# A change to a kernel

A Trainium2 kernel in raw Bass. Each change is traced through the code before it is run; then its result is given, and at the end why.

## The inputs

From the reference program:

~~~python
D_MODEL = 1024
BATCH = 1
SEQ = 256
DEPTH = 2
N_MIXERS = 2
PLE_DIM = 256
FFN_HIDDEN = ((8 * D_MODEL // 3 + 255) // 256) * 256
DA_HEADS = 8
DA_HEAD_DIM = D_MODEL // (2 * DA_HEADS)
Q_BLOCK = 128
NA_HEADS = 16
NA_HEAD_DIM = D_MODEL // NA_HEADS
GRID_W = 64
NA_KR = 8
NA_KC = 16
NORM_EPS = 1e-6
SUBLN_EPS = 1e-5
N_HEADS = 16
HEAD_DIM = D_MODEL // N_HEADS
HD = N_HEADS * HEAD_DIM
D_FF = ((8 * D_MODEL + 3 * 256 - 1) // (3 * 256)) * 256
BLOCK_Q = 128
N_A = DEPTH // 2
N_B = DEPTH - N_A
EPS = 1e-6
_drawn_inputs = setup_inputs
def setup_inputs(seed=0):
    out = dict(first_inputs(seed))
    for name, value in second_inputs(seed + 1).items():
        if name != "x":
            out[name + "_2"] = value
    return out
def setup_inputs(seed=0):
    import zlib
    import numpy as np
    out = dict(_drawn_inputs(seed))
    spreads = {}
    factors = {'norm_ple': 5.791,
     'da_lambda_k1': 8.0,
     'da_lambda_q2': 8.0,
     'na_b_qkv': 3.836,
     'attn_norm_g_2': 2.789,
     'shared_norm_g_2': 3.397,
     'shared_b_f_2': 5.372,
     'shared_k_norm_g_2': 8.0,
     'fox_q_norm_g_2': 8.0,
     'ple_norm_g_2': 8.0}
    for name, (base, spread) in spreads.items():
        noise = np.random.default_rng([zlib.crc32(name.encode()), seed]).standard_normal(out[name].shape)
        drawn = base * np.exp(spread * noise) if base else spread * noise
        out[name] = __import__('jax').numpy.asarray(drawn.astype(out[name].dtype))
    for name, factor in factors.items():
        out[name] = (out[name] * factor).astype(out[name].dtype)
    return out
~~~

## The kernel

This version passes the check below. Parts that the changes do not touch are left out, as marked.

~~~python
from contextlib import ExitStack
import math
import concourse.bass as bass
from concourse import mybir
F32 = mybir.dt.float32
F32R = mybir.dt.float32r
BF16 = mybir.dt.bfloat16
ALU = mybir.AluOpType
ACT = mybir.ActivationFunctionType
AX_X = mybir.AxisListType.X
P = 128
S = 256
T = S // P
D = 1024
KB = D // P
F = 2816
GC_COLS = 256
NG = F // GC_COLS
PD = 256
HG = 4
L_DA, L_NA, L_SB, L_FX = range(4)
LAYERS = 4
SCALE = 0.125
LAM_INIT = 0.8 - 0.6 * math.exp(-0.3 * 0)
MASKED = -1e30
EPS = 1e-6
SUB_EPS = 1e-5
RING = 6
AHEAD = RING - 1
U_QKV = 0
QK_UNITS, V_UNITS = KB // 2, KB // 4
GROUP_UNITS = QK_UNITS + V_UNITS
U_WO = U_QKV + HG * GROUP_UNITS
U_GU0 = U_WO + KB
U_FFN = U_GU0 + 4
U_PROJ_A = U_FFN + 6 * (NG - 1)
U_DOWN_LAST = U_PROJ_A + 1
U_PROJ_B = U_DOWN_LAST + 2
U_GATE = U_PROJ_B + 1
UNITS = U_GATE + KB
G_WO, G_DOWN, G_GATE, GROUPS = 4, 5, 6, 7
def count(labels):
    return {x: n + 1 for n, x in enumerate(labels)}
STEPS = [["evacqk"], ["turnqk"], ["scores0", "evacv"], ["scores1", "post0"], ["post1", "turnp0"],
         ["pv0", "turnp1"], ["pv1"], ["turno"]]
STEPS_FX = [["evacqk"], [], ["turnqk", "evacv"], ["scores0"], ["scores1", "post0"], ["turnp0", "post1"],
            ["pv0", "turnp1"], ["pv1"], ["turno"]]
def steps(L, s):
    table = STEPS_FX if L == L_FX else STEPS
    found = []
    for j in range(HG):
        r = s - GROUP_UNITS * j - QK_UNITS
        if 0 <= r < len(table):
            found += [(name, j) for name in table[r]]
    return found
def first_things(s):
    return s % GROUP_UNITS == QK_UNITS if s < U_WO else s in (U_WO, U_GU0)
def keys(L, t):
    return P if L >= L_SB and t == 0 else S
def p_blocks(L, t):
    n = keys(L, t) // P
    if L == L_DA:
        return [(0, b, k) for b in range(2) for k in range(n)]
    return [(q, b, k) for q in range(2) for b in range(2) for k in range(n)]
def turn_events():
    ev = []
    for L in range(LAYERS):
        for s in range(UNITS):
            if s == 0:
                ev += [("x", L, 0, q) for q in range(4)]
            if L == L_FX and s == 1:
                ev.append(("flog", L))
            if L == L_FX and s == 3:
                ev.append(("flogT", L))
            if L == L_FX and s == 4:
                ev.append(("fcum", L))
            for name, j in steps(L, s):
                if name == "turnqk":
                    ev += [("qk", L, j, t) for t in range(T)]
                elif name.startswith("turnp"):
                    t = int(name[-1])
                    ev += [("p", L, j, t, n) for n in range(len(p_blocks(L, t)) // 4)]
                elif name.startswith("pv"):
                    ev.append(("pv", L, j, int(name[-1])))
                elif name == "turno":
                    ev.append(("o", L, j))
            if s == U_GU0:
                ev += [("x", L, 1, q) for q in range(4)]
            if s == U_GU0 + 2:
                ev.append(("side", L))
            if U_FFN <= s < U_PROJ_A and (s - U_FFN) % 6 == 1:
# ... lines 92 to 94 left out
            if s == U_GATE:
                ev += [("x", L, 2, q) for q in range(4)]
    return ev
EV_LIST = turn_events()
EV = {x: n for n, x in enumerate(EV_LIST)}
SPLIT = count([x for x in EV_LIST if x[0] in ("x", "o", "g", "side")])
NORMS = [(L, n) for L in range(2) for n in range(3)] + [(1, 3)] + [(L, n) for L in range(2, 4) for n in range(3)]
NORM = count(NORMS)
ATT = count([(L, j, t) for L in range(LAYERS) for j in range(HG) for t in range(T)])
SOFT = count([(L, j, t) for L in (L_DA, L_NA, L_FX) for j in range(HG) for t in range(T)])
GAIN_MIX, GAIN_FFN, GAIN_PLE = [0, 8, 48, 56], [16, 24, 64, 72], [32, 40, 80, 88]
GAIN_SHARED, GAIN_SUB, GAIN_K, GAIN_Q, GAIN_ROWS = 96, 104, 105, 106, 107
def halves(q):
    return q // 2, q % 2
# ... lines 109 to 128 left out
def build(nc, a, out):
    ctx = ExitStack()
    with ctx:
        def sb(name, shape, dt=F32):
            return ctx.enter_context(nc.sbuf_tensor(name, shape, dt))
        def ps(name, shape):
            return ctx.enter_context(nc.psum_tensor(name, shape, F32))
        def sem(name):
            return ctx.enter_context(nc.semaphore(name))
# ... lines 138 to 191 left out
        rpb_dram = nc.dram_tensor("rpb_scratch", (120, 2, 31), F32, kind="Internal").ap()
        nfc_dram = nc.dram_tensor("nfc_scratch", (16, S), F32, kind="Internal").ap()
# ... lines 194 to 227 left out
        def acc_wait(eng, L, g, b, last):
            if g < HG:
                done, own = 2 * g + b // 2 + 1, b % 2 == 0
            else:
                done, own = 2 * HG + 3 * (g - HG) + b + 1, b < 3
            if own:
                eng.wait_ge(acc_done, (2 * HG + 3 * (GROUPS - HG)) * L + done)
            else:
                eng.wait_ge(unit_done, UNITS * L + last + 1)
        def wait_out(eng, e):
            eng.wait_ge(turn_out[e % 2], e // 2 + 1)
        def rs(L, n, t):
            i = NORM[(L, n)] - 1
            return rstd[:, i, t:t + 1]
# ... lines 242 to 244 left out
        def gate_up(L):
            if L < 2:
                return a["ffn_w_gate"][L], a["ffn_w_up"][L], 0
            return a["ffn_w_gu_2"][L - 2], a["ffn_w_gu_2"][L - 2], F
# ... lines 249 to 254 left out
        def _(sp):
            def load(u, parts, turns=0):
                if not isinstance(turns, int) or u >= RING:
                    sp.wait_ge(lo_done, turns * 6 + (u - RING + 1))
                for dst, src, n in parts:
                    sp.dma_start(dst, src).then_inc(weights_in[u % RING], 16 * n)
            def rows(w, kb, c0, c1):
                return w[kb * P:(kb + 1) * P, c0:c1]
            def gu_parts(L, u, b, c0):
                gate, up, at = gate_up(L)
                dst = raw[:, u % RING, :].rearrange("p (k s c) -> p s k c", k=2, s=2)
                parts = []
                for sx, (w, off) in enumerate(((gate, 0), (up, at))):
                    src = w[2 * b * P:(2 * b + 2) * P, bass.ds(c0 + off, GC_COLS)]
                    parts.append((dst[:, sx], src.rearrange("(k p) c -> p k c", p=P), 1))
                return parts
# ... lines 271 to 298 left out
                def proj_parts(u, half):
                    dst = raw[:, u % RING, :].rearrange("p (k c) -> p k c", k=2)
                    return [(dst, proj_w[L][:, half * 512:half * 512 + 512].rearrange("(k p) c -> p k c", p=P), 2)]
# ... lines 302 to 318 left out
        def _(pool):
            links = [0]
            def link(ins):
                links[0] += 1
                ins.then_inc(pool_link, 1)
                pool.wait_ge(pool_link, links[0])
# ... lines 325 to 361 left out
            def rms(dst, src, n, width, eps, ready):
                link(pool.tensor_scalar(dst, src, 1.0 / width, eps, ALU.mult, ALU.add))
                pool.tensor_tensor(dst, dst, powm[:, 0:n], ALU.pow).then_inc(ready, 1)
            def norm(L, n):
                i = NORM[(L, n)] - 1
                pool.wait_ge(ss_ready, 2 * (i + 1))
                rms(rstd[:, i, :], ss[:, i, :], 2, D, EPS, rstd_ready)
            def load_side(L):
                if L:
                    pool.wait_ge(turned, EV[("side", L - 1)] + 1)
                pool.dma_start(side[:, :, :], side_x[L].rearrange("(t p) c -> p t c", p=P)).then_inc(side_in, 16)
            def forget_bias(j):
                src = bias[:, 1, j, :].rearrange("p (x c) -> p x c", c=S)
                dst = bias[:, 0, j, :].rearrange("p (x c) -> p x c", c=S)
                m = incl[:, :].unsqueeze(1).to_broadcast([P, 4, P])
                pool.tensor_tensor(dst[:, :, 0:P], src[:, :, 0:P], m, ALU.add)
                pool.tensor_tensor(src[:, :, P:S], src[:, :, P:S], m, ALU.add).then_inc(bias_ready, 1)
            def load_nab(j):
                src = a["na_b_qkv"].rearrange("a (s c) -> a s c", s=3)[:, :, j * 256:j * 256 + 256]
                pool.dma_start(nab[:, j % 2, :].rearrange("p (s c) -> p s c", s=3),
                               src.to_broadcast([P, 3, 256])).then_inc(nab_in[j % 2], 16)
            for L in range(LAYERS):
                load_side(L)
                norm(L, 0)
                if L == L_FX:
                    pool.wait_ge(nfc_ready, 1)
                    pool.dma_start(nfc_dram[:, :], nfcT).then_inc(nfc_store, 16)
# ... lines 389 to 391 left out
                        .then_inc(nfc_load, 16)
                    pool.wait_ge(nfc_load, 16)
                    forget_bias(0)
                for s in range(U_GU0):
                    if L == L_NA and s < U_WO and s % GROUP_UNITS == 0:
                        j = s // GROUP_UNITS
                        if j >= 2:
                            pool.wait_ge(bank_out[3], GROUPS * L + j - 1)
                        load_nab(j)
                    for name, j in steps(L, s):
                        if L == L_FX and name == "evacqk":
                            for t in range(T):
                                pool.wait_ge(sh_ready, 2 * j + t + 1)
                                rms(r_h[:, t, :], ss_h[:, t, :], 8, 64, EPS, rh_ready)
                            if j + 1 < HG:
                                forget_bias(j + 1)
                        if L == L_DA and name.startswith("pv"):
                            t = int(name[-1])
                            pool.wait_ge(so_ready, 2 * j + t + 1)
                            rms(r_o[:, t, :], ss_o[:, t, :], 2, 128, SUB_EPS, ro_ready)
                norm(L, 1)
                if L == L_DA:
                    pool.wait_ge(rpb_store, 16)
                    pool.wait_ge(z_ready, ATT[(L_DA, HG - 1, T - 1)])
                    for t in range(T):
                        for r2 in range(2):
                            for j in range(HG):
                                for x in range(4):
                                    par, blk = x // 2, x % 2
# ... lines 421 to 436 left out
        def _(act):
            links = [0]
            def link(ins):
                links[0] += 1
                ins.then_inc(act_link, 1)
                act.wait_ge(act_link, links[0])
# ... lines 443 to 466 left out
            def split(u, parts, turns=0):
                act.wait_ge(weights_in[u % RING], turns * 32 + 32 * (u // RING + 1))
                if not isinstance(turns, int) or u >= RING:
                    act.wait_ge(unit_done, turns * 6 + (u - RING + 1))
                for c0, c1, g in parts:
                    scale = 1.0 if g is None else gain[:, g:g + 1]
                    ins = act.activation(whi[:, u % RING, c0:c1], raw[:, u % RING, c0:c1], ACT.Copy, scale=scale)
                ins.then_inc(hi_done, 1)
            def split_ahead(L, s):
                u = UNITS * L + s + AHEAD
                if u < LAYERS * UNITS:
                    split(u, unit_parts(u // UNITS, u % UNITS))
            def norm(L, n):
                i = NORM[(L, n)] - 1
                for t in range(T):
                    if 2 * i + t:
                        act.wait_ge(ss_ready, 2 * i + t)
                    act.activation(junk[:, :], h[:, t, :], ACT.Square, accum_out=ss[:, i, t:t + 1])\
                        .then_inc(ss_ready, 1)
            def turn_x(L, n):
                for q in range(4):
                    hf, t = halves(q)
                    e = EV[("x", L, n, q)]
                    act.wait_ge(turned, e + 1)
                    act.activation(xhi[:, 4 * hf:4 * hf + 4, t * P:(t + 1) * P],
                                   tb[e % 2][:, :].rearrange("p (k c) -> p k c", k=4), ACT.Copy).then_inc(turn_hi, 1)
                norm(L, n)
            def attention(L, name, j):
                t = int(name[-1]) if name[-1] in "01" else 0
                B = j % 2
                kk = keys(L, t)
                zt = z[:, t, :].rearrange("p (x c) -> p x c", c=S)[:, :, 0:kk]
                if name == "evacqk":
                    if L == L_NA:
                        return
                    act.wait_ge(rstd_ready, NORM[(L, 0)])
                    for t in range(T):
                        acc_wait(act, L, j, t, GROUP_UNITS * j + QK_UNITS - 1)
                        act.activation(qkv[:, B, t, 0:512], acc[t][:, :], ACT.Copy, scale=rs(L, 0, t))\
                            .then_inc(bank_out[t], 1)
                    if L == L_FX:
                        for t in range(T):
                            act.wait_ge(bank_out[t], GROUPS * L + j + 1)
                            act.activation(nab[:, t, 0:512], qkv[:, B, t, 0:512], ACT.Square).then_inc(sq_ready, 1)
                elif name == "turnqk":
                    for t in range(T):
                        e = EV[("qk", L, j, t)]
                        act.wait_ge(turned, e + 1)
                        src = tb[e % 2][:, :].rearrange("p (k c) -> p k c", k=4)
                        dst = qkT[:, :, t * P:(t + 1) * P]
                        if L == L_FX:
                            act.activation(dst[:, 0:2], src[:, 0:2], ACT.Copy, scale=gain[:, GAIN_Q:GAIN_Q + 1])
                            ins = act.activation(dst[:, 2:4], src[:, 2:4], ACT.Copy,
                                                 scale=gain[:, GAIN_K:GAIN_K + 1])
                        else:
                            ins = act.activation(dst, src, ACT.Copy)
                        ins.then_inc(turn_out[e % 2], 1)
                elif name.startswith("scores"):
                    if L == L_SB:
                        act.wait_ge(z_ready, ATT[(L, j, t)])
                        tmp = aT[:, t, :].rearrange("p (x c) -> p x c", c=S)[:, :, 0:kk]
                        act.activation(tmp, zt, ACT.Sigmoid, scale=-1.0)
                        act.activation(zt, zt, ACT.Sigmoid).then_inc(sp_ready, 1)
                    else:
                        if L == L_FX:
                            act.wait_ge(mx_ready, 2 * j + t + 1)
                        else:
# ... lines 534 to 537 left out
                        ins.then_inc(e_ready, 1)
                elif name.startswith("turnp"):
                    e = EV[("p", L, j, t, 0)]
                    act.wait_ge(turned, e + 1)
                    act.activation(aT[:, t, 0:512], tb[e % 2][:, :], ACT.Copy).then_inc(turn_out[e % 2], 1)
                elif name.startswith("pv"):
                    e = EV[("pv", L, j, t)]
                    if L == L_DA:
                        act.wait_ge(turned, e + 1)
                        for x in range(2):
                            ins = act.activation(aT[:, t, x * P:(x + 1) * P], tb[e % 2][:, x * P:(x + 1) * P], ACT.Square,
                                                 accum_out=ss_o[:, t, x:x + 1])
                        ins.then_inc(so_ready, 1)
                    if L == L_SB:
                        act.wait_ge(turned, e + 1)
                        act.activation(o[:, t, :], tb[e % 2][:, 0:256], ACT.Copy).then_inc(turn_out[e % 2], 1)
                elif name == "turno":
                    e = EV[("o", L, j)]
                    act.wait_ge(turned, e + 1)
                    act.activation(ohi[:, 2 * j:2 * j + 2, :], tb[e % 2][:, :].rearrange("p (k c) -> p k c", k=2),
                                   ACT.Copy).then_inc(turn_hi, 1)
            def hidden_sig(L, t, g):
                act.activation(aT[:, 0, t * 256:t * 256 + 256], sc[:, t, 0:256], ACT.Sigmoid, scale=rs(L, 1, t))\
                    .then_inc(sig_done, 1)
            act.wait_ge(gains_ready, 1)
            for u in range(AHEAD):
                split(u, unit_parts(0, u))
            for L in range(LAYERS):
                base = UNITS * L
                for s in range(U_FFN):
                    if s == 0:
                        turn_x(L, 0)
                    if s == U_GU0:
                        turn_x(L, 1)
                    if not first_things(s):
                        split_ahead(L, s)
                    for name, j in steps(L, s):
                        attention(L, name, j)
                    if L == L_DA and s == 0:
                        act.wait_ge(gains_ready, 2)
                    if L == L_DA and s == 2:
                        act.wait_ge(lam_dot, 2)
                        act.activation(lam[:, 2:4], lam[:, 0:2], ACT.Exp).then_inc(lam_exp, 1)
                    if L == L_SB and s == 2:
                        act.wait_ge(wf_g, 1)
                        act.activation(wfhi[:, :, :], wfg[:, :, :], ACT.Copy).then_inc(wf_hi, 1)
                    if L == L_FX and s == 2:
                        wait_out(act, EV[("flog", L)])
                        link(act.activation(f2[:, :, :], f[:, :, :], ACT.Abs))
                        link(act.activation(f2[:, :, :], f2[:, :, :], ACT.Exp, scale=-1.0))
                        act.activation(f2[:, :, :], f2[:, :, :], ACT.Ln, bias=1.0).then_inc(f_sp, 1)
                    if s == U_GU0 + 2:
                        e = EV[("side", L)]
                        act.wait_ge(turned, e + 1)
                        act.activation(phi[:, :, :], tb[e % 2][:, :].rearrange("p (k c) -> p k c", k=2), ACT.Copy)\
                            .then_inc(turn_hi, 1)
                    if first_things(s):
                        split_ahead(L, s)
                g0 = 13 * L
                act.wait_ge(rstd_ready, NORM[(L, 1)])
                act.wait_ge(gu_done, g0 + 1)
                hidden_sig(L, 0, 0)
                act.wait_ge(unit_done, base + U_GU0 + 4)
                hidden_sig(L, 1, 0)
                def ffn_body(i, peeled):
                    for b in range(6):
                        if b == 1:
                            for t in range(T):
                                e = EV[("g", L, 0, t)]
                                act.wait_ge(turned, i * 2 + (e + 1))
                                act.activation(ghi[:, :, t * P:(t + 1) * P],
                                               tb[e % 2][:, 0:256].rearrange("p (k c) -> p k c", k=2),
                                               ACT.Copy).then_inc(turn_hi, 1)
                        if b == 4:
                            act.wait_ge(gu_done, i + (g0 + 2))
                            hidden_sig(L, 0, i)
                            act.wait_ge(unit_done, i * 6 + (base + U_FFN + 4))
                            hidden_sig(L, 1, i)
                        if peeled:
                            split_ahead(L, U_FFN + 6 * i + b)
                        else:
                            u = base + U_FFN + b + AHEAD
                            split(u, unit_parts(L, U_FFN + b + AHEAD), i)
                with act.Fori(0, NG - 2) as i:
# ... lines 622 to 654 left out
        def _(dve):
            links = [0]
            def link(ins):
                links[0] += 1
                ins.then_inc(dve_link, 1)
                dve.wait_ge(dve_link, links[0])
            def split(u, parts, turns=0):
                dve.wait_ge(hi_done, turns * 6 + (u + 1))
                for c0, c1, g in parts:
                    w, hi, lo = (x[:, u % RING, c0:c1] for x in (raw, whi, wlo))
                    if g is None:
                        ins = dve.tensor_tensor(lo, w, hi.bitcast(F32), ALU.subtract)
                    else:
                        ins = dve.scalar_tensor_tensor(out=lo, in0=w, scalar=gain[:, g:g + 1],
                                                       in1=hi.bitcast(F32), op0=ALU.mult, op1=ALU.subtract)
                ins.then_inc(lo_done, 1)
            def split_ahead(L, s):
                u = UNITS * L + s + AHEAD
                if u < LAYERS * UNITS:
                    split(u, unit_parts(u // UNITS, u % UNITS))
            def lo_half(label, lo, hi, src, e, turns=0, per=0):
                dve.wait_ge(turn_hi, turns * per + SPLIT[label])
                dve.tensor_tensor(lo, src, hi.bitcast(F32), ALU.subtract).then_inc(turn_out[e % 2], 1)
            def turn_x(L, n):
                for q in range(4):
                    hf, t = halves(q)
                    e = EV[("x", L, n, q)]
                    at = (slice(None), slice(4 * hf, 4 * hf + 4), slice(t * P, (t + 1) * P))
                    lo_half(("x", L, n, q), xlo[at], xhi[at],
                            tb[e % 2][:, :].rearrange("p (k c) -> p k c", k=4), e)
            def add_to_h(L, g, last):
                for q in range(4):
                    hf, t = halves(q)
                    acc_wait(dve, L, g, q, last)
                    hq = h[:, t, hf * 512:hf * 512 + 512]
                    dve.tensor_tensor(hq, acc[q][:, :], hq, ALU.add).then_inc(bank_out[q], 1)
            def scores(L, j, t):
                kk = keys(L, t)
                zt = z[:, t, :].rearrange("p (x c) -> p x c", c=S)[:, :, 0:kk]
# ... lines 694 to 696 left out
                elif L in (L_NA, L_SB):
                    dve.wait_ge(bias_ready, HG + T)
                elif L == L_FX:
                    dve.wait_ge(bias_ready, HG + T + j + 1)
                dve.wait_ge(scores_done, ATT[(L, j, t)])
                if L == L_SB:
# ... lines 703 to 743 left out
            def attention(L, name, j):
                t = int(name[-1]) if name[-1] in "01" else 0
                B = j % 2
                if name in ("evacqk", "evacv"):
                    dve.wait_ge(rstd_ready, NORM[(L, 0)])
                    half, c0, c1 = (0, 0, 512) if name == "evacqk" else (1, 512, 768)
                    if L == L_NA:
                        dve.wait_ge(nab_in[B], 16 * (j // 2 + 1))
                        for t in range(T):
                            b = 2 * half + t
                            acc_wait(dve, L, j, b, GROUP_UNITS * j + (GROUP_UNITS if half else QK_UNITS) - 1)
                            dve.scalar_tensor_tensor(out=qkv[:, B, t, c0:c1], in0=acc[b][:, 0:c1 - c0],
                                                     scalar=rs(L, 0, t), in1=nab[:, B, c0:c1], op0=ALU.mult,
                                                     op1=ALU.add).then_inc(bank_out[b], 1)
                    elif half:
                        for t in range(T):
                            acc_wait(dve, L, j, 2 + t, GROUP_UNITS * (j + 1) - 1)
                            dve.tensor_scalar(qkv[:, B, t, c0:c1], acc[2 + t][:, 0:256], rs(L, 0, t), None,
                                              ALU.mult).then_inc(bank_out[2 + t], 1)
                    if L == L_FX and not half:
                        for t in range(T):
                            dve.wait_ge(sq_ready, 2 * j + t + 1)
                            dve.tensor_reduce(ss_h[:, t, :], nab[:, t, 0:512].rearrange("p (x c) -> p x c", c=64),
                                              AX_X, ALU.add).then_inc(sh_ready, 1)
                elif name == "turnqk" and L == L_FX:
                        for t in range(T):
                            dve.wait_ge(rh_ready, 2 * j + t + 1)
                            x = qkv[:, B, t, 0:512].rearrange("p (x c) -> p x c", c=64)
                            dve.tensor_tensor(x, x, r_h[:, t, :].unsqueeze(2).to_broadcast([P, 8, 64]), ALU.mult)\
                                .then_inc(qk_ready, 1)
                elif name == "scores0":
                    scores(L, j, 0)
                elif name == "scores1":
                    scores(L, j, 1)
                elif name.startswith("post"):
                    after_exp(L, j, t)
                elif name.startswith("turnp"):
                    if ("p", L, j, t, 1) in EV:
                        e = EV[("p", L, j, t, 1)]
                        dve.wait_ge(turned, e + 1)
                        dve.tensor_copy(aT[:, t, 512:1024], tb[e % 2][:, :]).then_inc(turn_out[e % 2], 1)
                elif name.startswith("pv"):
                    e = EV[("pv", L, j, t)]
                    src = tb[e % 2]
                    if L == L_DA:
                        dve.wait_ge(ro_ready, 2 * j + t + 1)
                        dve.tensor_tensor(o[:, t, :].rearrange("p (x c) -> p x c", x=2),
# ... lines 791 to 804 left out
            def hidden(L, wait_base, turns=0, per=0):
                for t in range(T):
                    sg = aT[:, 0, t * 256:t * 256 + 256]
                    dve.wait_ge(sig_done, turns * per + (wait_base + t + 1))
                    dve.scalar_tensor_tensor(out=sg, in0=sc[:, t, 256:512], scalar=rs(L, 1, t), in1=sg,
                                             op0=ALU.mult, op1=ALU.mult).then_inc(gmid, 1)
                for t in range(T):
                    sg = aT[:, 0, t * 256:t * 256 + 256]
                    dve.wait_ge(gmid, turns * per + (wait_base + t + 1))
                    dve.scalar_tensor_tensor(out=aT[:, 1, t * 256:t * 256 + 256], in0=sc[:, t, 0:256],
                                             scalar=rs(L, 1, t), in1=sg, op0=ALU.mult, op1=ALU.mult)\
                        .then_inc(gu_out, 1)
# ... lines 817 to 826 left out
            dve.wait_ge(gains_ready, 2)
            for u in range(1, AHEAD):
                split(u, unit_parts(0, u))
            for L in range(LAYERS):
                base = UNITS * L
                for s in range(U_FFN):
                    if s == 0:
                        turn_x(L, 0)
                    if s == U_GU0:
                        add_to_h(L, G_WO, U_GU0 - 1)
                        turn_x(L, 1)
                    if not first_things(s):
                        split_ahead(L, s)
                    for name, j in steps(L, s):
                        attention(L, name, j)
                    if L == L_DA and s == 1:
                        dve.wait_ge(misc_in, 16 * 7)
                        for i in range(2):
                            dve.tensor_tensor_reduce(out=lam_in[:, 2 * i, :], in0=lam_in[:, 2 * i, :],
                                                     in1=lam_in[:, 2 * i + 1, :], scale=1.0, scalar=0.0,
                                                     op0=ALU.mult, op1=ALU.add, accum_out=lam[:, i:i + 1])\
                                .then_inc(lam_dot, 1)
                    if L == L_DA and s == 3:
                        dve.wait_ge(lam_exp, 1)
                        link(dve.tensor_tensor(lam[:, 0:1], lam[:, 3:4], lam[:, 2:3], ALU.subtract))
                        link(dve.tensor_scalar(lam[:, 1:2], lam[:, 0:1], -LAM_INIT, None, ALU.add))
                    if L == L_SB and s == 1:
                        dst = wfg[:, :, :].rearrange("p k (j q b) -> p q (k j) b", q=2, b=2)
                        src = wf[:, :, :].rearrange("p k (j b q) -> p q (k j) b", q=2, b=2)
# ... lines 856 to 860 left out
                        ins.then_inc(wf_g, 1)
                    if L == L_SB and s == 3:
                        dve.wait_ge(wf_hi, 1)
                        dve.tensor_tensor(wflo[:, :, :], wfg[:, :, :], wfhi[:, :, :].bitcast(F32), ALU.subtract)\
                            .then_inc(wf_ready, 1)
                    if L == L_FX and s == 1:
# ... lines 867 to 876 left out
                        ins.then_inc(turn_out[e % 2], 1)
                    if L == L_FX and s == 2:
                        dve.wait_ge(f_sp, 1)
                        link(dve.tensor_scalar(f[:, :, :], f[:, :, :], 0.0, 1.0 / SCALE, ALU.min, ALU.mult))
                        dve.scalar_tensor_tensor(out=f2[:, :, :], in0=f2[:, :, :], scalar=1.0 / SCALE,
                                                 in1=f[:, :, :], op0=ALU.mult, op1=ALU.subtract).then_inc(f_ready, 1)
                    if L == L_FX and s == 3:
                        e = EV[("flogT", L)]
                        dve.wait_ge(turned, e + 1)
# ... lines 886 to 888 left out
                        dve.tensor_tensor_scan(nfcT, ones_sb[0:16, 0:1].to_broadcast([16, S]), fT, 0.0, ALU.mult, ALU.add)\
                            .then_inc(nfc_ready, 1)
                    if L == L_FX and s == 4:
                        e = EV[("fcum", L)]
                        dve.wait_ge(turned, e + 1)
                        ins = dve.tensor_scalar(nfc[:, :, :], tb[e % 2][:, 0:32].rearrange("p (t c) -> p t c", t=T),
                                                SCALE, None, ALU.mult)
                        ins.then_inc(turn_out[e % 2], 1)
                        wait_out(dve, e)
                    if s == U_GU0 + 2:
                        e = EV[("side", L)]
                        lo_half(("side", L), plo[:, :, :], phi[:, :, :],
                                tb[e % 2][:, :].rearrange("p (k c) -> p k c", k=2), e)
                    if first_things(s):
                        split_ahead(L, s)
                dve.wait_ge(rstd_ready, NORM[(L, 1)])
                hidden(L, 2 * NG * L)
                def ffn_body(i, peeled):
                    for b in range(6):
                        if b == 1:
                            for t in range(T):
                                e = EV[("g", L, 0, t)]
                                at = (slice(None), slice(None), slice(t * P, (t + 1) * P))
                                lo_half(("g", L, 0, t), glo[at], ghi[at],
                                        tb[e % 2][:, 0:256].rearrange("p (k c) -> p k c", k=2), e, i, 2)
                        if b == 4:
                            hidden(L, 2 * NG * L + 2, i, 2)
                        if peeled:
                            split_ahead(L, U_FFN + 6 * i + b)
                        else:
                            split(base + U_FFN + b + AHEAD, unit_parts(L, U_FFN + b + AHEAD), i)
                with dve.Fori(0, NG - 2) as i:
                    ffn_body(i, False)
                ffn_body(NG - 2, True)
                for s in range(U_PROJ_A, UNITS):
                    if s == U_PROJ_A:
                        for t in range(T):
                            e = EV[("g", L, NG - 1, t)]
                            at = (slice(None), slice(None), slice(t * P, (t + 1) * P))
                            lo_half(("g", L, NG - 1, t), glo[at], ghi[at],
                                    tb[e % 2][:, 0:256].rearrange("p (k c) -> p k c", k=2), e)
# ... lines 930 to 956 left out
        def _(pe):
            def use(e, turns=0):
                if e >= 2:
                    pe.wait_ge(turn_out[e % 2], turns + e // 2)
            def ready(u, turns=0):
                pe.wait_ge(lo_done, turns * 6 + (u + 1))
            def three(dst, xh, xl, wh, wl, first, last):
                pe.matmul(dst, xh, wh, start=first, stop=False)
                pe.matmul(dst, xh, wl, start=False, stop=False)
                return pe.matmul(dst, xl, wh, start=False, stop=last)
# ... lines 967 to 996 left out
            def gu_unit(L, s, b, turns=0):
                u = UNITS * L + s
                ready(u, turns)
                for t in range(T):
                    if b == 0:
                        if s == U_GU0:
                            pe.wait_ge(z_ready, ATT[(L, HG - 1, T - 1)])
                        else:
                            pe.wait_ge(gu_out, turns * 2 + (2 * NG * L + t + 1))
# ... lines 1006 to 1028 left out
            def turn(e, blocks, width=P):
                for n, src in enumerate(blocks):
                    rows, cols = src.shape[0], src.shape[1]
                    ins = pe.transpose(tb[e % 2][0:cols, n * rows:(n + 1) * rows], src, ident[0:rows, 0:rows])
                ins.then_inc(turned, 1)
            def turn_x(L, n, h_ready):
                for q in range(4):
                    hf, t = halves(q)
                    e = EV[("x", L, n, q)]
                    use(e)
                    h_ready(q)
                    turn(e, [h[:, t, (4 * hf + k) * P:(4 * hf + k + 1) * P] for k in range(4)])
            def attention(L, name, j):
                t = int(name[-1]) if name[-1] in "01" else 0
                B = j % 2
                if name == "turnqk":
                    for t in range(T):
                        e = EV[("qk", L, j, t)]
                        use(e)
                        if L == L_FX:
                            pe.wait_ge(qk_ready, 2 * j + t + 1)
                        else:
                            pe.wait_ge(bank_out[t], GROUPS * L + j + 1)
                        turn(e, [qkv[:, B, t, k * P:(k + 1) * P] for k in range(4)])
                elif name.startswith("scores"):
                    for tt in range(T):
                        wait_out(pe, EV[("qk", L, j, tt)])
                    n = ATT[(L, j, t)] - 1
                    if n:
                        pe.wait_ge(z_ready, n)
                    if L and j == 0 and t == 0:
                        pe.wait_ge(proj_out, 4 * L)
                    kk = keys(L, t)
                    for q in range(2):
                        for b in range(2):
                            ins = pe.matmul(sc[:, q, b * S:b * S + kk], qkT[64 * q:64 * q + 64, b, t * P:(t + 1) * P],
                                            qkT[64 * q:64 * q + 64, 2 + b, 0:kk], start=True, stop=True)
                    ins.then_inc(scores_done, 1)
                elif name.startswith("turnp"):
                    if L == L_DA:
                        pe.wait_ge(a_ready, 2 * j + t + 1)
                    elif L == L_SB:
                        pe.wait_ge(arg_ready, 2 * j + t + 1)
                    else:
                        pe.wait_ge(e_ready, SOFT[(L, j, t)])
                    blocks = p_blocks(L, t)
                    for n in range(len(blocks) // 4):
                        e = EV[("p", L, j, t, n)]
                        use(e)
                        turn(e, [z[:, t, q * 512 + b * 256 + k * P:q * 512 + b * 256 + (k + 1) * P]
                                 for q, b, k in blocks[4 * n:4 * n + 4]])
                elif name.startswith("pv"):
                    e = EV[("pv", L, j, t)]
                    use(e)
                    blocks = p_blocks(L, t)
                    for n in range(len(blocks) // 4):
                        wait_out(pe, EV[("p", L, j, t, n)])
                    nk = keys(L, t) // P
                    for kt in range(nk):
                        pe.wait_ge(bank_out[2 + kt], GROUPS * L + j + 1)
                    for n, (q, b, k) in enumerate(blocks):
                        w = P if L == L_DA else 64
                        c = b * P + (0 if L == L_DA else 64 * q)
                        ins = pe.matmul(tb[e % 2][:, c:c + w], aT[:, t, n * P:(n + 1) * P],
                                        qkv[:, B, k, 512 + c:512 + c + w], start=(k == 0), stop=(k == nk - 1))
                    ins.then_inc(turned, 1)
                elif name == "turno":
                    e = EV[("o", L, j)]
                    use(e)
                    for t in range(T):
                        wait_out(pe, EV[("pv", L, j, t)])
                    turn(e, [o[:, t, k * P:(k + 1) * P] for k in range(2) for t in range(T)])
            def turn_g(L, g, wait, turns=0):
                for t in range(T):
                    e = EV[("g", L, g, t)]
                    use(e, turns)
                    pe.wait_ge(gu_out, turns * 2 + (wait + t + 1))
                    turn(e, [aT[:, 1, t * 256 + k * P:t * 256 + (k + 1) * P] for k in range(2)])
            def down_unit(L, s, b, g, first, last, turns=0):
                if b == 0:
                    for t in range(T):
                        e = EV[("g", L, g, t)]
                        pe.wait_ge(turn_out[e % 2], turns + (e // 2 + 1))
                wide_unit(L, s, b, ghi, glo, first, last, G_DOWN, [(0, 512), (512, 1024)], turns)
# ... lines 1113 to 1119 left out
            for L in range(LAYERS):
                def h_start(q):
                    if L == 0:
                        pe.wait_ge(x_in, 32)
                    elif L == 2:
                        pe.wait_ge(fin_ready, q + 1)
                    else:
                        pe.wait_ge(bank_out[q], GROUPS * L)
                for s in range(U_FFN):
                    if s == 0:
                        turn_x(L, 0, h_start)
                    if s == U_GU0:
                        turn_x(L, 1, lambda q: pe.wait_ge(bank_out[q], GROUPS * L + G_WO + 1))
                    if L == L_FX and s == 1:
                        e = EV[("flog", L)]
                        use(e)
# ... lines 1136 to 1143 left out
                        ins.then_inc(turned, 1)
                    if L == L_FX and s == 3:
                        e = EV[("flogT", L)]
                        use(e)
                        pe.wait_ge(f_ready, 1)
                        turn(e, [f2[:, t, :] for t in range(T)])
                    if L == L_FX and s == 4:
                        e = EV[("fcum", L)]
                        use(e)
                        pe.wait_ge(nfc_ready, 1)
                        turn(e, [nfcT[:, t * P:(t + 1) * P] for t in range(T)])
                    for name, j in steps(L, s):
                        attention(L, name, j)
                    if s == U_GU0 + 2:
                        e = EV[("side", L)]
                        use(e)
                        pe.wait_ge(side_in, 16 * (L + 1))
                        turn(e, [side[:, t, k * P:(k + 1) * P] for k in range(2) for t in range(T)])
                    if s < U_WO:
                        if s in (0, 2):
                            for q in range(2):
                                wait_out(pe, EV[("x", L, 0, q + s)])
                        qkv_unit(L, s)
                    elif s < U_GU0:
                        kb = s - U_WO
                        wait_out(pe, EV[("o", L, kb // 2)])
                        wide_unit(L, s, kb, ohi, olo, kb == 0, kb == KB - 1, G_WO, [(0, 512), (512, 1024)])
                    else:
                        if s in (U_GU0, U_GU0 + 2):
                            for q in range(2):
                                wait_out(pe, EV[("x", L, 1, q + (2 if s > U_GU0 else 0))])
                        gu_unit(L, s, s - U_GU0)
                def ffn_body(i, first):
                    for b in range(4):
                        if b == 1:
                            turn_g(L, 0, 2 * NG * L, i)
                        gu_unit(L, U_FFN + b, b, i)
                    for b in range(2):
                        down_unit(L, U_FFN + 4 + b, b, 0, first and b == 0, False, i)
# ... lines 1183 to 1196 left out
_INS = ['x', 'p', 'norm_mix', 'norm_ffn', 'norm_ple', 'norm_final', 'da_w_qkv', 'da_w_o', 'da_lambda_q1',
# ... lines 1198 to 1202 left out
def kernel(**inputs):
# ... lines 1204 to 1209 left out
    for name in _INS:
        x = _np.ascontiguousarray(inputs[name])
        arrays[f"in_{name}"] = x
        args[name] = nc.dram_tensor(f"in_{name}", x.shape, _mybir.dt.from_np(x.dtype), kind="ExternalInput").ap()
    out = nc.dram_tensor("out", (1, S, D), _mybir.dt.float32, kind="ExternalOutput").ap()
# ... lines 1215 to 1218 left out
~~~

## The check

Each version is built for the chip and then run in the instruction-level simulator with its race detector on. The run must end, and the outputs must be finite and agree with the reference within bounds. A version can fail by a data race, a semaphore race, a deadlock, NaN or inf, wrong values, a read of memory that it has not written, or a refusal by the build. The simulator fills memory that was never written with NaN and refuses most reads of bytes that still belong to an earlier tile. The race detector takes semaphore waits and drains, with what follows from them, as order. Queue order serves between TensorE's matmuls and transposes, except in the row-tile case below; on another engine it does not order a compute instruction's write after an earlier compute instruction's read, whatever the distance. It also counts as data races, when nothing orders them, two engines on one PSUM bank and 32-partition quadrant, reads included; two matmuls from different row tiles of one tiling mode into one bank and quadrant; and two Pool instructions in which different Q7 cores both read or both write the same 16 partitions, the cores being counted from each operand's start partition. A wait on an engine's compute instruction covers its earlier compute instructions. Most reads of SBUF or PSUM bytes last written under another tensor's name are refused, padding included.

## Change 1, to the kernel above

~~~diff
--- before.py
+++ after.py
@@ -26,7 +26,7 @@
 EPS = 1e-6
 SUB_EPS = 1e-5
 RING = 6
-AHEAD = RING - 1
+AHEAD = RING - 2
 U_QKV = 0
 QK_UNITS, V_UNITS = KB // 2, KB // 4
 GROUP_UNITS = QK_UNITS + V_UNITS
@@ -41,20 +41,43 @@
 G_WO, G_DOWN, G_GATE, GROUPS = 4, 5, 6, 7
 def count(labels):
     return {x: n + 1 for n, x in enumerate(labels)}
-STEPS = [["evacqk"], ["turnqk"], ["scores0", "evacv"], ["scores1", "post0"], ["post1", "turnp0"],
-         ["pv0", "turnp1"], ["pv1"], ["turno"]]
-STEPS_FX = [["evacqk"], [], ["turnqk", "evacv"], ["scores0"], ["scores1", "post0"], ["turnp0", "post1"],
-            ["pv0", "turnp1"], ["pv1"], ["turno"]]
-def steps(L, s):
-    table = STEPS_FX if L == L_FX else STEPS
+PE_STEPS = {
+    L_DA: [["evacqk"], ["turnqk"], ["scores0"], ["scores1"], [], ["turnp0"], ["pv0", "turnp1"], ["pv1"], ["turno"]],
+    L_NA: [["evacqk"], ["turnqk"], ["scores0"], ["scores1"], ["turnp0"], ["pv0", "turnp1"], ["pv1"], ["turno"]],
+    L_SB: [["evacqk"], ["turnqk"], ["scores0"], ["scores1"], [], ["turnp0"], ["pv0", "turnp1"], ["pv1"], ["turno"]],
+    L_FX: [["evacqk"], [], ["turnqk"], ["scores0"], ["scores1"], ["turnp0"], ["pv0", "turnp1"], ["pv1"], ["turno"]],
+}
+ACT_STEPS = {
+    L_DA: [["evacqk"], ["turnqk"], [], ["exp0"], ["exp1"], ["turnp0"], ["|", "pv0", "turnp1"], ["pv1"], ["turno"]],
+    L_NA: [["evacqk"], ["turnqk"], [], ["exp0"], ["turnp0", "exp1"], ["|", "turnp1"], [], ["turno"]],
+    L_SB: [["evacqk"], ["turnqk"], [], ["exp0"], ["exp1"], ["turnp0"], ["|", "pv0", "turnp1"], ["pv1"], ["turno"]],
+    L_FX: [["evacqk"], [], ["turnqk"], [], ["exp0"], ["turnp0", "exp1"], ["|", "turnp1"], [], ["turno"]],
+}
+DVE_STEPS = {
+    L_DA: [["|"], ["|"], ["evacv", "scores0"], ["scores1"], ["post0"], ["post1"], ["|", "turnp1", "pv0"], ["pv1"],
+           ["turno"]],
+    L_NA: [["evacqk"], ["|"], ["evacv", "scores0"], ["scores1"], ["turnp0", "post0"],
+           ["pv0", "|", "turnp1", "post1"], ["pv1"], ["turno"]],
+    L_SB: [["|"], ["|"], ["evacv", "scores0"], ["scores1"], ["post0"], ["post1", "turnp0"], ["|", "turnp1", "pv0"],
+           ["pv1"], ["turno"]],
+    L_FX: [["evacqk"], ["headnorm"], ["evacv"], ["scores0"], ["scores1"], ["turnp0", "post0"],
+           ["pv0", "|", "turnp1", "post1"], ["pv1"], ["turno"]],
+}
+def steps(tables, L, s):
     found = []
     for j in range(HG):
         r = s - GROUP_UNITS * j - QK_UNITS
-        if 0 <= r < len(table):
-            found += [(name, j) for name in table[r]]
+        if 0 <= r < len(tables[L]):
+            found += [(name, j) for name in tables[L][r]]
     return found
-def first_things(s):
-    return s % GROUP_UNITS == QK_UNITS if s < U_WO else s in (U_WO, U_GU0)
+def around_split(tables, L, s):
+    before, after = [], []
+    for j in range(HG):
+        names = [x for x, g in steps(tables, L, s) if g == j]
+        at = names.index("|") if "|" in names else len(names)
+        before += [(x, j) for x in names[:at]]
+        after += [(x, j) for x in names[at + 1:]]
+    return before, after
 def keys(L, t):
     return P if L >= L_SB and t == 0 else S
 def p_blocks(L, t):
@@ -74,7 +97,7 @@
                 ev.append(("flogT", L))
             if L == L_FX and s == 4:
                 ev.append(("fcum", L))
-            for name, j in steps(L, s):
+            for name, j in steps(PE_STEPS, L, s):
                 if name == "turnqk":
                     ev += [("qk", L, j, t) for t in range(T)]
                 elif name.startswith("turnp"):
@@ -398,7 +421,7 @@
                         if j >= 2:
                             pool.wait_ge(bank_out[3], GROUPS * L + j - 1)
                         load_nab(j)
-                    for name, j in steps(L, s):
+                    for name, j in steps(PE_STEPS, L, s):
                         if L == L_FX and name == "evacqk":
                             for t in range(T):
                                 pool.wait_ge(sh_ready, 2 * j + t + 1)
@@ -521,7 +544,7 @@
                         else:
                             ins = act.activation(dst, src, ACT.Copy)
                         ins.then_inc(turn_out[e % 2], 1)
-                elif name.startswith("scores"):
+                elif name.startswith("exp"):
                     if L == L_SB:
                         act.wait_ge(z_ready, ATT[(L, j, t)])
                         tmp = aT[:, t, :].rearrange("p (x c) -> p x c", c=S)[:, :, 0:kk]
@@ -569,9 +592,11 @@
                         turn_x(L, 0)
                     if s == U_GU0:
                         turn_x(L, 1)
-                    if not first_things(s):
-                        split_ahead(L, s)
-                    for name, j in steps(L, s):
+                    before, after = around_split(ACT_STEPS, L, s)
+                    for name, j in before:
+                        attention(L, name, j)
+                    split_ahead(L, s)
+                    for name, j in after:
                         attention(L, name, j)
                     if L == L_DA and s == 0:
                         act.wait_ge(gains_ready, 2)
@@ -591,8 +616,6 @@
                         act.wait_ge(turned, e + 1)
                         act.activation(phi[:, :, :], tb[e % 2][:, :].rearrange("p (k c) -> p k c", k=2), ACT.Copy)\
                             .then_inc(turn_hi, 1)
-                    if first_things(s):
-                        split_ahead(L, s)
                 g0 = 13 * L
                 act.wait_ge(rstd_ready, NORM[(L, 1)])
                 act.wait_ge(gu_done, g0 + 1)
@@ -765,7 +788,7 @@
                             dve.wait_ge(sq_ready, 2 * j + t + 1)
                             dve.tensor_reduce(ss_h[:, t, :], nab[:, t, 0:512].rearrange("p (x c) -> p x c", c=64),
                                               AX_X, ALU.add).then_inc(sh_ready, 1)
-                elif name == "turnqk" and L == L_FX:
+                elif name == "headnorm":
                         for t in range(T):
                             dve.wait_ge(rh_ready, 2 * j + t + 1)
                             x = qkv[:, B, t, 0:512].rearrange("p (x c) -> p x c", c=64)
@@ -835,9 +858,11 @@
                     if s == U_GU0:
                         add_to_h(L, G_WO, U_GU0 - 1)
                         turn_x(L, 1)
-                    if not first_things(s):
-                        split_ahead(L, s)
-                    for name, j in steps(L, s):
+                    before, after = around_split(DVE_STEPS, L, s)
+                    for name, j in before:
+                        attention(L, name, j)
+                    split_ahead(L, s)
+                    for name, j in after:
                         attention(L, name, j)
                     if L == L_DA and s == 1:
                         dve.wait_ge(misc_in, 16 * 7)
@@ -899,8 +924,6 @@
                         e = EV[("side", L)]
                         lo_half(("side", L), plo[:, :, :], phi[:, :, :],
                                 tb[e % 2][:, :].rearrange("p (k c) -> p k c", k=2), e)
-                    if first_things(s):
-                        split_ahead(L, s)
                 dve.wait_ge(rstd_ready, NORM[(L, 1)])
                 hidden(L, 2 * NG * L)
                 def ffn_body(i, peeled):
@@ -1152,7 +1175,7 @@
                         use(e)
                         pe.wait_ge(nfc_ready, 1)
                         turn(e, [nfcT[:, t * P:(t + 1) * P] for t in range(T)])
-                    for name, j in steps(L, s):
+                    for name, j in steps(PE_STEPS, L, s):
                         attention(L, name, j)
                     if s == U_GU0 + 2:
                         e = EV[("side", L)]
~~~

### Trace

1. Hunks in order.
 - `AHEAD` goes from 5 to 4; it feeds `split_ahead`, the prologue loops and `ffn_body`. It touches raw/whi/wlo slots `u % RING`, `hi_done` and `lo_done`.
 - `STEPS`/`STEPS_FX` become per-engine tables. `steps` takes a table, `first_things` goes, and `around_split` cuts a step at "|".
 - `turn_events` and Pool use `PE_STEPS`, so the `e` numbers, `tb[e % 2]` and `turn_out` change order.
 - ACT "scores" becomes "exp"; both split positions are replaced.
 - DVE FX "turnqk" becomes "headnorm"; both split positions are replaced.
 - PE uses `PE_STEPS`.

2. Split ring. Does depth 4 leave a gap or repeat a unit? The prologue covers 0..3, step 0 does unit 4, step 35 does 39 = U_FFN+3, and the loop with i=0, b=0 does `U_FFN + b + AHEAD` = 40. The loop's last trip, i=8, b=5, does U_FFN+57; peeled i=9, b=0 does U_FFN+58. The sequence has no gap. The parts used in the loop reach offset U_FFN+9, inside the period-6 region that ends at U_PROJ_A = U_FFN+60. ACT waits `unit_done` ≥ u-5, so at step s (u=s+4) it needs unit s-2. SP waits `lo_done` ≥ u-5, independent of `AHEAD`. Slots stay guarded.

3. Weaker knowledge. ACT formerly learnt at step s that unit s-1 was done; now only s-2. Did any write rest on that? `xhi`, `ohi`, `ghi`, `phi` and `qkT` are written after `act.wait_ge(turned, e + 1)`, and PE's later transpose covers its earlier matmuls. Accumulator reads use `acc_wait`. `hidden_sig` waits `gu_done` or `unit_done` explicitly. The printed writers do not depend on the split wait.

4. Event numbering. PE emits x, flog/flogT/fcum, steps, side in `turn_events` order. Within a step both lists come from the same `PE_STEPS`. `SPLIT` counts x, o, g, side; ACT's "turno" rows equal PE's (8, 7, 8, 8), so `turn_hi` increments keep that order. Group j=3 ends at s=22+8=30. Unit kb=6 is s=30 and runs after PE's step list, so `wait_out(pe, EV[("o", L, kb // 2)])` is reachable.

5. Differential layer, middle group. The events run p0, pv0, p1, pv1, qk0', qk1', o.
 - r2: PE scores0; DVE evacv then scores0. r3: scores1 on PE waits `z_ready` from r2; ACT exp0. r4: ACT exp1, DVE post0. r5: DVE post1; PE turnp0 waits `a_ready` from r4; ACT evacuates p0.
 - r6: PE pv0, then p1, whose `use` needs p0 out. ACT evacuates the next evacqk, splits, squares pv0, then takes p1. DVE splits, then pv0 through Pool's `ro_ready`.
 - r7: PE pv1 needs pv0 out (DVE r6); qk1' needs pv1 out, which DVE does at r7 after ACT pv1 and Pool. ACT runs pv1 before turnqk', so there is no loop.
 - r8: turno needs qk0' out, done by ACT at r7. No cycle.

6. Neighbourhood layer. Does ACT's turnp0 before exp1 deadlock? PE turnp0 at r4 needs only `e_ready` of exp0 (r3). At r5 PE does pv0, p10, p11: p11 uses pv0's buffer, which DVE releases with "pv0" before its split. DVE's split waits for `hi_done`, and ACT splits first at r5, then turnp1. PE pv1 at r6 needs p10 and p11, both evacuated at r5. At r7 qk1' needs o out: ACT turno precedes turnqk, and DVE turno precedes its split. It runs on.

7. Stick-breaking layer. The events are p00, pv0, p10, p11, pv1. p11 needs pv0 out; ACT lists "pv0" before "turnp1", so its pv0 copy needs only the already issued pv0 matmul. ACT exp writes `aT[:, t]` as scratch: it waits `z_ready`, which follows `scores_done`, which follows the preceding group's PE pv reads. DVE's turnp1 at r6 waits for `turned` of PE's turnp1, which waits for `arg_ready` of post1 at r5, so scratch and transposed data do not meet on the printed path. The increment of `arg_ready` inside `after_exp` is left out.

8. Forgetting layer. headnorm at r1 waits `rh_ready`, which Pool raises after DVE's r0 reduction; at r7 of the old group the order is pv1, then headnorm'. PE turnqk at r2 waits `qk_ready`. ACT's next square write into `nab` follows turnqk, whose chain includes `qk_ready`, hence the earlier reduction. At r8 DVE does turno before evacv', and qk1' gets its buffer. At s=4, split(8) now precedes fcum on DVE; PE's fcum needs only `nfc_ready` from s=3, and ACT's split(8) needs unit 2. No wait closes a ring.

9. Single-buffered operands. `qkT` is rewritten after `turned` of qk', behind scores1. `sc` is rewritten after `z_ready` ≥ n. `z[:, 0]` is rewritten by DVE after `scores_done` of the next group, and PE issued turnp0 and turnp1 of the old one earlier (r5, r6 against r8 in DA/SB, r9 in FX; r4, r5 against r8 in NA). `o` is rewritten after the next pv, behind turno. PSUM `tb` sharing by ACT and DVE is serialized by `turn_hi` or `ro_ready`.

10. The moved post is the sharpest question. For NA the old order was post0 and post1 before turnp0, so PE's wait on turnp0 happened to cover post0 before DVE pv0. Now turnp0 comes first, and the `turned` wait no longer covers post0. The Trainium skill (the VectorE page) states that queue order does not make a same-engine read after write safe. Does the code need that accidental chain? In the old forgetting layer DVE's turnp0 for t=0 had no event (four blocks, so n=1 does not exist), and PE's pv0 waited ACT and, through `bank_out`, DVE's evacv, which comes before post0; post0 there was not covered either, yet that version passes. Post and pv in that layer must therefore carry their own order; whether NA shares those lines lies in left-out `after_exp` and `attention`. Also, old FX ran post1 before pv0, so the statistics must be separate per t there, and the interleaving post0, pv0, post1 overwrites nothing. No printed line shows a race.

11. FFN and side. At s=32 turn_x already preceded the split. At b=4, hidden needs unit U_FFN+6i+3, whose split was at b=5 of the preceding trip (for i=0, s=35). turn_g at b=1 needs `gu_out` and, through `use`, the earlier release of its buffer. All reachable with depth 4.

12. Weighing. No cycle, gap or unguarded rewrite appears. The riskiest access is NA's DVE pv0 reading post0's result; it is closed only by inference from the FX order in step 10, while reuse by the next group is closed by `dve.wait_ge(scores_done, ATT[(L, j, t)])`. The residual risk is a race in left-out lines. Forecast: the version passes.

Verdict before the run: it passes the check (chance of passing: 80 in 100).

### Result

The version passed the check.

## Why change 1 passed

A near version deadlocked:

~~~text
DeadlockException: Deadlock detected!
simulate(): machine quiescent with 22 timeline(s) still parked — deadlock:
  core 0 I-104: parked on SemWait { wait: SyncWait { sync_type: semaphore, id: 107, ant_name: Some("lo_done"), wait_mode: sem_ge_imm, wait_value: Some(16), wait_reg: None }, receive_overhead_ns: 0 }
  core 0 I-1247: parked on SemWait { wait: SyncWait { sync_type: semaphore, id: 121, ant_name: Some("turned"), wait_mode: sem_ge_imm, wait_value: Some(12), wait_reg: None }, receive_overhead_ns: 8 }
[cut]
~~~

From that version to this one:

~~~diff
--- before.py
+++ after.py
@@ -55,11 +55,11 @@
 }
 DVE_STEPS = {
-    L_DA: [["|"], ["|"], ["scores0"], ["scores1", "evacv"], ["post0"], ["post1"], ["|", "turnp1", "pv0"], ["|", "pv1"],
+    L_DA: [["|"], ["|"], ["evacv", "scores0"], ["scores1"], ["post0"], ["post1"], ["|", "turnp1", "pv0"], ["pv1"],
            ["turno"]],
-    L_NA: [["evacqk"], ["|"], ["scores0"], ["scores1", "evacv"], ["turnp0", "post0"],
+    L_NA: [["evacqk"], ["|"], ["evacv", "scores0"], ["scores1"], ["turnp0", "post0"],
            ["pv0", "|", "turnp1", "post1"], ["pv1"], ["turno"]],
-    L_SB: [["|"], ["|"], ["scores0"], ["scores1", "evacv"], ["post0"], ["post1", "turnp0"], ["|", "turnp1", "pv0"],
+    L_SB: [["|"], ["|"], ["evacv", "scores0"], ["scores1"], ["post0"], ["post1", "turnp0"], ["|", "turnp1", "pv0"],
            ["pv1"], ["turno"]],
-    L_FX: [["evacqk"], ["headnorm"], ["|"], ["scores0", "evacv"], ["scores1"], ["turnp0", "post0"],
+    L_FX: [["evacqk"], ["headnorm"], ["evacv"], ["scores0"], ["scores1"], ["turnp0", "post0"],
            ["pv0", "|", "turnp1", "post1"], ["pv1"], ["turno"]],
 }
~~~

The tightest place is the differential layer at r7, s = 11 for group 0. The events there are pv1 = 9, then group 1's qk = 10 and 11. PE's `use(e)` for event 11 needs event 9's buffer released; in this layer DVE's pv1 does that, after ACT's pv1 and Pool. ACT must pass `act.wait_ge(turned, e + 1)`, `turned` ≥ 12, in group 1's turnqk before it splits unit 15.

DVE's split of unit 15 waits `hi_done` ≥ 16, which that ACT split raises. DVE must therefore run pv1 before its split. The row `["pv1"]` has no "|", so `around_split` puts it before.

The near version's row was `["|", "pv1"]`. DVE waited for `hi_done` 16, ACT for `turned` 12, PE for pv1's release and DVE for ACT: a cycle. I-1247, parked on `turned` 12, fits ACT there. I-104, parked on `lo_done` 16, fits SP's load of unit 21 behind the missing split (likely, since the message names no engines).

The rule comes from the code: each engine queue blocks at its first unmet wait. The moved evacv entries are not in this cycle. Restoring "|" alone: not run.

On a chip. No chip run of this version is shown, and a pass in the simulator leaves that open.

The trace in hindsight. The deciding step is 5: it names "qk1' needs pv1 out, which DVE does at r7". Its closing reason, "ACT runs pv1 before turnqk', so there is no loop", is incomplete: the near version leaves ACT's order unchanged and deadlocks. The missing fact is that DVE's pv1 stands before its split; step 6 makes that check for the neighbourhood layer.

Step 12 ranks step 10's post0 read as the riskiest, not this wait. Step 10 rests on the left-out `after_exp` and `attention` lines and infers from the old FX order; step 7 leaves `arg_ready` open. The pass settles both for the simulator only.

To carry over. When per-engine step tables are reordered around a split that hands work from ACT to DVE, check that each PSUM buffer release PE needs for ACT's pre-split wait stands before DVE's split too.
